# A change to a kernel

A Trainium2 kernel in raw Bass. Each change is traced through the code before it is run; then its result is given, and at the end why.

## The inputs

From the reference program:

~~~python
D_MODEL = 1024
BATCH = 1
SEQ = 512
DEPTH = 2
HEAD_DIM = 64
N_HEADS = 8
N_KV = 2
HPG = N_HEADS // N_KV
ATTN_W = N_HEADS * HEAD_DIM
KV_W = N_KV * HEAD_DIM
CONV_CH = D_MODEL - ATTN_W
CONV_W = 3
D_MIX = ATTN_W + CONV_CH
CMP_BLOCK = 32
CMP_STRIDE = 16
CMP_HIDDEN = 256
SEL_BLOCK = 64
SEL_TOPN = 16
WINDOW = 512
WIN_QBLOCK = 128
SEL_QCHUNK = 64
D_FF = 2816
N_EXPERTS = 8
TOP_K = 2
D_FF_EXPERT = 1408
N_DENSE = (DEPTH + 1) // 2
N_MOE = DEPTH // 2
ALPHA = (2 * DEPTH) ** 0.25
BETA = (8 * DEPTH) ** -0.25
LN_EPS = 1e-5
NEG = -1e30
FORCE = 1e9
SPLIT_WIDTHS = (ATTN_W, KV_W, KV_W, KV_W, KV_W, KV_W, KV_W, 3 * N_HEADS, CONV_CH, CONV_CH, CONV_CH)
D_IN = sum(SPLIT_WIDTHS)
DEPTH_2 = 1
D_RNN = 1024
RNN_BLOCKS = 8
RNN_BLOCK_W = D_RNN // RNN_BLOCKS
CONV_W_2 = 4
LRU_C = 8.0
HEAD_DIM_2 = 128
D_ATTN = N_HEADS * HEAD_DIM_2
ROT_DIM = HEAD_DIM_2 // 4
ROPE_THETA = 500000.0
DILATED_GROUPS = ((128, 1), (512, 4), (2048, 16))
NEG_INF = -1e30
D_IN_2 = sum(IN_WIDTHS)
def setup_inputs(seed=0):
    out = dict(first_inputs(seed))
    for name, value in second_inputs(seed + 1).items():
        if name != "x":
            out[name + "_2"] = value
    return out
def setup_inputs(seed=0):
    import zlib
    import numpy as np
    out = dict(_drawn_inputs(seed))
    spreads = {}
    factors = {'cmp_pos': 3.45,
     'cmp_b1': 8.0,
     'cmp_b2': 7.091,
     'g_norm_2': 8.0,
     'b_mod_2': 6.474,
     'b_gate_2': 42.957,
     'conv_b_2': 8.0,
     'b_a_2': 64.0,
     'b_x_2': 64.0,
     'g_final_2': 8.01}
    for name, (base, spread) in spreads.items():
        noise = np.random.default_rng([zlib.crc32(name.encode()), seed]).standard_normal(out[name].shape)
        drawn = base * np.exp(spread * noise) if base else spread * noise
        out[name] = jnp.asarray(drawn.astype(out[name].dtype))
    for name, factor in factors.items():
        out[name] = (out[name] * factor).astype(out[name].dtype)
    return out
~~~

## The kernel

This version passes the check below. Parts that the changes do not touch are left out, as marked.

~~~python
from contextlib import ExitStack, contextmanager
import numpy as np
import concourse.bass as bass
from concourse import mybir
F32 = mybir.dt.float32
F32R = mybir.dt.float32r
I32 = mybir.dt.int32
U32 = mybir.dt.uint32
ALU = mybir.AluOpType
ACT = mybir.ActivationFunctionType
AX = mybir.AxisListType
P = 128
S = 512
D = 1024
KT = D // P
ST = S // P
# ... lines 17 to 19 left out
HD = 64
# ... lines 21 to 32 left out
EXPERTS = 8
# ... lines 34 to 37 left out
RING = 3
# ... lines 39 to 44 left out
K_ID = 0
# ... lines 46 to 52 left out
K_STEP = K_TRI + P
K_ALL = K_STEP + EXPERTS
VECTORS = [("ln_in_g", 8), ("ln_in_b", 8), ("ln1_g", 16), ("ln1_b", 16), ("ln2_g", 16), ("ln2_b", 16),
           ("cmp_b1", 8), ("conv_w", 24), ("b2dup", DEPTH),
# ... lines 57 to 62 stand in the diff
    for name, rows in VECTORS:
        if name in FIRST_OF:
            stage, row = FIRST_OF[name], 0
        where[name] = stage * P + row
        row += rows
        assert row <= P
# ... lines 69 to 71 left out
    for name, rows in VECTORS:
        used[WHERE[name] // P] = WHERE[name] % P + rows
    return used
def vector_sources(a, name):
    v = a[name]
    if name == "cmp_pos":
        return v.rearrange("l v (t q) d -> (l v t) (q d)", q=2)
    if name in ("b_a_2", "b_x_2"):
        return v.rearrange("l k p -> (l k) p")
    form = {1: "(k p) -> k p", 2: "l (k p) -> (l k) p", 3: "l v (k p) -> (l v k) p"}[len(v.shape)]
    return v.rearrange(form, p=P)
WHERE = vector_places()
STAGE_ROWS = stage_rows()
# ... lines 85 to 114 left out
M_GATES = 6
# ... lines 116 to 133 left out
B2_O = B2_TAIL + 2 * KT
N_ALL = B2_O + KT
# ... lines 136 to 159 left out
class Lane:
    def __init__(self, eng, sem):
        self.eng, self.sem, self.n, self.turn = eng, sem, 0, 0
    def step(self, ins):
        ins.then_inc(self.sem, 1)
        self.n += 1
    def settle(self):
        self.eng.wait_ge(self.sem, self.turn + self.n)
# ... lines 168 to 176 left out
def build(nc, a, out):
    with ExitStack() as ctx:
        def sb(name, shape, dt=F32, stack=ctx):
            return stack.enter_context(nc.sbuf_tensor(name, shape, dt))
        def sem(name):
            return ctx.enter_context(nc.semaphore(name))
        def at(name, shape, place, dt=F32):
            return nc.alloc_sbuf_tensor_at(name, shape, dt, offset=place)
        bank = [ctx.enter_context(nc.psum_tensor(f"bank{b}", [P, 512], F32)) for b in range(8)]
# ... lines 186 to 190 left out
        cst = sb("cst", [P, K_ALL])
        par = sb("par", [P, 3 * P])
        at_h = nc.sbuf_base
        H = sb("H", [P, KT, S])
        at_hh = nc.sbuf_base
        HH = sb("HH", [P, KT, S], F32R)
        at_hl = nc.sbuf_base
        HL = sb("HL", [P, KT, S], F32R)
        mean_w = sb("mean_w", [P, P])
        eps = sb("eps", [P, 2])
        sq = sb("sq", [P, 2, S])
        rstd = sb("rstd", [P, S])
# ... lines 203 to 205 left out
        ident = cst[:, K_ID:K_ID + P]
        causal = cst[:, K_CAUSAL:K_CAUSAL + P]
# ... lines 208 to 213 stand in the diff
            GA = sb("GA", [P, ST, 3, HEADS], stack=s)
            KC = sb("KC", [P, GROUPS, NCMP], stack=s)
# ... lines 216 to 232 left out
            with ExitStack() as s2:
# ... lines 234 to 237 left out
                Z = sb("Z", [P, 2, 2], stack=s2)
# ... lines 239 to 280 left out
        before = at("before", [P, ST + 1, EXPERTS], small + 2688)
# ... lines 282 to 300 left out
        with ExitStack() as s:
            with ExitStack() as s2:
                XC = sb("XC", [P, KT, S], stack=s2)
# ... lines 304 to 306 left out
            with ExitStack() as s2:
                GH = sb("GH", [P, KT, S], F32R, stack=s2)
                RH = sb("RH", [P, KT, S], F32R, stack=s2)
                RL = sb("RL", [P, KT, S], F32R, stack=s2)
                GL = sb("GL", [P, KT, S], F32R, stack=s2)
            s.enter_context(nc.sbuf_tensor("three_places", [P, 3 * KT, S], F32))
            with ExitStack() as s2:
# ... lines 314 to 319 left out
                s2.enter_context(nc.sbuf_tensor("wa_place", [P, 2 * KT * P + S + 4], F32))
# ... lines 321 to 344 left out
            sig = [t2[:, 0, :], t2[:, 1, :], sq[:, 0, :], sq[:, 1, :]]
            with ExitStack() as s2:
# ... lines 347 to 355 stand in the diff
        tile_done = sem("tile_done")
        bank_free = [sem(f"bank_free{b}") for b in range(RING)]
        vec_step = sem("vec_step")
        act_step = sem("act_step")
        setup_done = sem("setup_done")
        par_T = sem("par_transposed")
        par_ready = sem("par_ready")
        c_ready = sem("c_act_ready")
        mod_landed = [sem(f"mod_landed{r}") for r in range(RING)]
        mod_summed = sem("mod_chunk_summed")
# ... lines 366 to 372 stand in the diff
        sq_ready = sem("sq_ready")
        sq_used = sem("sq_used")
        std_ready = sem("std_ready")
        rs_ready = sem("rs_ready")
        xn_ready = sem("xn_ready")
        h_ready = sem("h_ready")
        hh_ready = sem("hh_ready")
        hl_ready = sem("hl_ready")
# ... lines 381 to 470 left out
        t2_done = sem("t2_done")
# ... lines 472 to 478 stand in the diff
            c = WHERE[name] + k
            return par[:, c:c + 1]
        def slab(w, c):
            return w[:, c:c + P].rearrange("(k p) n -> p k n", p=P)
        def taken(eng, n):
            eng.wait_ge(bank_free[n % RING], n // RING + 1)
        def take(ins, n):
            ins.then_inc(bank_free[n % RING], 1)
        @block.sync
        def _(sp):
            def load(n, src, kt=KT):
                if not isinstance(n, int) or n >= RING:
                    sp.wait_ge(weights_split, n - (RING - 1))
                sp.dma_start(raw[slot][:, 0:kt, :], src).then_inc(raw_landed[slot], 16)
            def granule(g, owner):
                kind, s, j, i = ORDER[g]
                slot = g % GRAN
                if g >= GRAN:
                    sp.wait_ge(gran_split, g - GRAN + 1)
# ... lines 498 to 507 left out
                sp.dma_start(dst, src).then_inc(gran_landed[slot], 16)
            def slot_rows(s):
                sp.dma_start(xs[s % 2][:, :], x_rows[s * P:(s + 1) * P, :]).then_inc(xs_landed[s % 2], 16)
            def slot_out(s):
                sp.wait_ge(ys_ready, PRIMED + 2 * (s + 1))
                sp.dma_start(y_rows[s * P:(s + 1) * P, :], ys[s % 2][:, :]).then_inc(y_stored, 16)
            def experts_in():
                owner = [slice(e, e + 1) for e in range(EXPERTS)]
                sp.wait_ge(tile_done, BASE_FFN[1])
                for g in range(GRAN):
                    granule(g, owner[0])
                sp.wait_ge(x_scattered, 16 * 2 * ST)
                slot_rows(0)
                slot_rows(1)
                sp.wait_ge(owner_ready, 1)
# ... lines 523 to 525 left out
                for g in range(GRAN, len(ORDER)):
# ... lines 527 to 533 left out
                    if p == 11 and t + 2 < SLOTS:
                        sp.wait_ge(turn_done, 5 * t if t >= 1 else 2)
                        slot_rows(t + 2)
# ... lines 537 to 544 stand in the diff
                for t in range(4):
                    order += [C_CG + P * t, C_U + P * t, C_BG + P * t]
# ... lines 547 to 552 stand in the diff
                    load(n, slab(a["w_o"][l], k * P))
                if l == 1:
                    experts_in()
                    continue
                with sp.Fori(0, DENSE_PARTS) as e:
# ... lines 558 to 577 left out
            assert len(order) == N_ALL - BASE_2
            for k, (w, c) in enumerate(order):
# ... lines 580 to 588 stand in the diff
                pool.wait_ge(head_done, n + 1)
                pool.tensor_tensor(rest[slot][:, 0:kt, :], raw[slot][:, 0:kt, :], head[slot][:, 0:kt, :],
                                   ALU.subtract).then_inc(weights_split, 1)
# ... lines 592 to 630 left out
        def _(pe):
            def tile(n, hi, lo, kt=KT, cols=S, use=None, ready=None):
                static = n if isinstance(n, int) else use[0]
                slot = static % RING
                pe.wait_ge(weights_split, n + 1)
                if static >= RING:
                    pe.wait_ge(bank_free[slot], static // RING if isinstance(n, int) else use[1])
                last = None
                for k in range(kt):
                    if ready:
                        ready(k)
                    for w, act, first, final in ((head, hi, True, False), (head, lo, False, False),
                                                 (rest, hi, False, True)):
                        last = pe.matmul(bank[slot][:, 0:cols], w[slot][:, k, :], act[:, k, 0:cols],
                                         start=(k == 0 and first), stop=(k == kt - 1 and final))
                last.then_inc(tile_done, 1)
# ... lines 647 to 661 left out
            def tiles(n0, count, hi, lo, ready=None):
                done = 0
                if ready:
                    together(n0, hi, lo, ready)
                    done = 2
                turns_ = (count - done) // RING
                if turns_ > 1:
                    with pe.Fori(0, turns_) as i:
                        for j in range(RING):
                            n = n0 + done + j
                            tile(i * RING + n, hi, lo, use=(n, i + n // RING))
# ... lines 673 to 689 stand in the diff
                pe.wait_ge(mod_summed, MOD_CHUNKS)
                for i in range(N_MOD):
# ... lines 692 to 715 stand in the diff
                    for m in range(2):
                        b = bank[3 + 2 * kv + m]
# ... lines 718 to 723 left out
                tiles(n0 + M_GATES, 2, HH, HL)
# ... lines 725 to 753 left out
            def compressed_scores(l):
# ... lines 755 to 757 left out
                for t in range(HEADS // 2):
                    for i in range(ST):
                        c = (t * ST + i) * NCMP
                        for r in range(2):
                            rows = slice(HD * r, HD * r + HD)
# ... lines 763 to 850 left out
            def ffn():
                n0 = BASE_FFN[0]
                tiles(n0, 2 * PT, HH, HL, ready=lambda k: pe.wait_ge(hl_ready, KT + k + 1))
# ... lines 854 to 860 left out
                with pe.Fori(0, DENSE_PARTS - 1) as e:
                    down(e)
                    for j in range(2 * PT):
                        n = n0 + N_PART + j
                        tile(e * N_PART + n, HH, HL, use=(n, e * (N_PART // RING) + n // RING))
                down(DENSE_PARTS - 1)
                mean_of_sum(2)
                mod_columns()
                var(2)
# ... lines 870 to 876 stand in the diff
                    t, b = q // 2, q % 2
                    if q >= 6:
                        pe.wait_ge(ht_ready, q - 5)
                    for k in range(4):
                        last = pe.transpose(bank[q % 6][:, k * P:(k + 1) * P], H[:, 4 * b + k, t * P:(t + 1) * P], ident)
# ... lines 882 to 1015 left out
            def attention2():
# ... lines 1017 to 1032 left out
                def values_turned(h):
# ... lines 1034 to 1036 left out
                    for t in range(ST):
                        ins = pe.transpose(bank[3 + h % 2][:, t * P:(t + 1) * P], vh[:, t * P:(t + 1) * P], ident)
# ... lines 1039 to 1049 left out
                def turn(s):
# ... lines 1051 to 1053 left out
                    for k in range(s % ST + 1):
                        ins = pe.transpose(bank[5][:, k * P:(k + 1) * P], P2[:, s % 2, k * P:(k + 1) * P], ident)
                    ins.then_inc(t2_done, 1)
                def values(s):
# ... lines 1058 to 1061 left out
                    for k in range(i + 1):
                        ins = pe.matmul(bank[3 + h % 2][:, i * P:(i + 1) * P], V2[:, h % 2, k, :], PT2[:, k, :],
                                        start=(k == 0), stop=(k == i))
                    ins.then_inc(pv2_done, 1)
# ... lines 1066 to 1082 left out
            for kind, k in TAIL[3:]:
                if kind == "gate":
                    tile(B2_GATE[k], HH, HL)
                else:
# ... lines 1087 to 1111 stand in the diff
                        for d in range(2):
                            act.dma_start(stage[row + l:row + l + 1, st, d * HD:(d + 1) * HD],
                                          a["cmp_b2"][l, 0:1, :]).then_inc(sem_stage, 16)
                else:
                    act.dma_start(stage[row:row + rows, st, :], vector_sources(a, name)).then_inc(sem_stage, 16)
# ... lines 1117 to 1124 left out
            def make_head(n, kt=KT, use=None):
                static = n if use is None else use[0]
                slot = static % RING
                landed = 16 * (static // RING + 1) if use is None else use[1]
                act.wait_ge(raw_landed[slot], landed)
                if static >= RING:
                    act.wait_ge(tile_done, n - (RING - 1))
                act.activation(head[slot][:, 0:kt, :], raw[slot][:, 0:kt, :], ACT.Copy).then_inc(head_done, 1)
            def heads_ahead(first, count):
                for n in range(first + 2, first + count + 2):
                    if n < N_ALL:
                        make_head(n)
# ... lines 1137 to 1157 stand in the diff
                    act.wait_ge(gran_landed[slot], landed)
                    if not isinstance(g, int) or g >= GRAN:
                        act.wait_ge(gran_done, g - GRAN + 1)
                    act.activation(head_m[slot][:, 0:width], raw_m[slot][:, 0:width], ACT.Copy).then_inc(gran_head, 1)
                def turned(q, b, dst, chunks):
                    act.wait_ge(turn_done, q + 1)
                    act.activation(dst, bank[4 + b][:, 0:chunks * P].rearrange("p (c n) -> p c n", n=P), ACT.Copy) \
# ... lines 1165 to 1221 left out
                for q in range(2 * ST):
                    t, b = q // 2, q % 2
                    act.wait_ge(ht_done, q + 1)
                    act.activation(H_tok[:, t, b * 512:(b + 1) * 512], bank[q % 6][:, :], ACT.Copy).then_inc(ht_ready, 1)
# ... lines 1226 to 1228 left out
                for t in range(ST):
                    act.activation(H_tok[:, t, :], H_tok[:, t, :], ACT.Copy, scale=ALPHA).then_inc(h_scaled, 1)
# ... lines 1231 to 1243 left out
                for t in range(ST):
                    act.wait_ge(mix_ready, t + 1)
                    act.activation(bsd[:, t:t + 1], bmv[:, t, 1:2], ACT.Sqrt, bias=eps[:, 0:1]).then_inc(bstd_ready, 1)
                    act.wait_ge(bof_ready, t + 1)
                    act.activation(H_tok[:, t, :], H_tok[:, t, :], ACT.Identity, bias=bof[:, t:t + 1],
                                   scale=bsd[:, t:t + 1]).then_inc(norm_ready, 1)
                for k in [c for c in CHUNKS if c % 2 == 0]:
# ... lines 1251 to 1262 stand in the diff
                    act.wait_ge(tile_done, BASE_MIX[1])
                    act.wait_ge(x_zeroed, 16 * SLOTS)
                compression_weights(l)
                def keys(kind):
# ... lines 1267 to 1269 left out
                    lane.step(act.activation(K4[0:64, kind, 0, :], bank[n % RING][0:64, :], ACT.Copy))
                    take(act.activation(K4[64:128, kind, 1, :], bank[n % RING][64:128, :], ACT.Copy), n)
                    lane.settle()
                    taken(act, n)
                    for g in range(GROUPS):
                        rows, other = slice(64 * g, 64 * g + 64), slice(64 - 64 * g, 128 - 64 * g)
# ... lines 1276 to 1285 left out
                for kv in range(2):
                    for m in range(2):
                        j = 2 * kv + m
                        act.wait_ge(bsum_ready, 4 * l + j + 1)
                        act.activation(HG[:, kv, m, :], bank[3 + j][:, 0:2 * NCMP], ACT.Gelu_apprx_tanh,
                                       bias=bsum[:, j:j + 1]).then_inc(gelu_ready, 1)
# ... lines 1292 to 1308 left out
                def exps(s):
# ... lines 1310 to 1313 left out
                    for r in range(2):
                        act.activation(Psw[:, s % 2, r, 0:w], bank[3 + r][:, 0:w], ACT.Exp,
                                       bias=nb[:, s % 2, r:r + 1], accum_out=Z[:, s % 2, r:r + 1]).then_inc(exp_ready, 1)
# ... lines 1317 to 1358 left out
                def gate_up(e, after=None):
                    for j in range(PT):
# ... lines 1361 to 1366 left out
                        act.activation(UH[:, j, :], gu[:, j % 2, :], ACT.Copy).then_inc(uh_ready, 1)
# ... lines 1368 to 1390 left out
            squares(4, squares_in)
            act.wait_ge(norm_T, KT)
            make_head(B2_X)
            make_head(B2_X + 1)
            act.dma_start(WA[:, 0, :, :], a["w_a_2"][0].rearrange("k p n -> p k n")).then_inc(b2_landed, 16)
            act.dma_start(WA[:, 1, :, :], a["w_x_2"][0].rearrange("k p n -> p k n")).then_inc(b2_landed, 16)
# ... lines 1397 to 1403 stand in the diff
            act.activation(lamc[:, 1, :], lamc[:, 0, :], ACT.Exp, scale=-1.0).then_inc(lam_exp, 1)
            for j, o in enumerate((sinT, cosT)):
# ... lines 1406 to 1427 left out
            for k in range(KT):
                act.wait_ge(ix_ready, k + 1)
                act.activation(XC[:, k, :], R[:, k, :], ACT.Exp, scale=lamc[:, 6, k:k + 1]).then_inc(decay_ready, 1)
# ... lines 1431 to 1436 left out
            for k in range(KT):
                act.wait_ge(lru_q, k + 1)
                act.activation(R[:, k, :], R[:, k, :], ACT.Sqrt).then_inc(root_ready, 1)
# ... lines 1440 to 1459 left out
            def attention2():
# ... lines 1461 to 1472 left out
                def gate_in(k):
                    n = B2_GATE[k]
                    take(act.activation(sig[k % GATE_AHEAD], bank[n % RING][:, :], ACT.Sigmoid,
                                        bias=col("b_gate_2", KT + k)), n)
                def exps(s):
                    w = (s % ST + 1) * P
                    act.wait_ge(m2_ready, s + 1)
                    act.activation(P2[:, s % 2, 0:w], P2[:, s % 2, 0:w], ACT.Exp, bias=n2[:, s % 2:s % 2 + 1],
                                   scale=-1.0, accum_out=z2[:, s % 2:s % 2 + 1]).then_inc(e2_ready, 1)
                def turned(s):
# ... lines 1483 to 1486 left out
                    act.activation(PT2[:, 0:i + 1, :], bank[5][:, 0:(i + 1) * P].rearrange("p (k q) -> p k q", q=P),
                                   ACT.Copy).then_inc(pt2_ready, 1)
                def head_out(h):
                    act.wait_ge(u2_ready, h + KT + 1)
                    act.activation(RH[:, h, :], oz[:, :], ACT.Copy).then_inc(u2h_ready, 1)
# ... lines 1492 to 1517 left out
            for n, (kind, k) in enumerate(TAIL):
# ... lines 1519 to 1521 left out
                if kind == "gate":
                    act.wait_ge(tile_done, n + 1)
                    if k >= GATE_AHEAD:
                        taken(act, B2_ATT[k - GATE_AHEAD])
                    take(act.activation(sig[k % GATE_AHEAD], bank[n % RING][:, :], ACT.Sigmoid,
                                        bias=col("b_gate_2", KT + k)), n)
                    make_head(n + 3)
                else:
# ... lines 1530 to 1543 stand in the diff
            def step(ins):
                lane.step(ins)
                lane.settle()
            for primed in (u_ready,):
                dve.sem_inc(primed, PRIMED)
            dve.memset(mean_w[:, :], 1.0 / D).then_inc(setup_done, 1)
# ... lines 1550 to 1561 stand in the diff
                ins = dve.tensor_tensor(rstd[:, :], H[:, 0, :] if k == 1 else rstd[:, :], H[:, k, :], ALU.add)
                if k == KT - 1:
                    ins.then_inc(sum_ready, 1)
                else:
                    step(ins)
            def mod_chunk(c):
# ... lines 1568 to 1570 left out
                for k in range(1, KT):
                    ins = dve.scalar_tensor_tensor(out=out, in0=mod_raw[c % RING][:, k, :], scalar=c_act[:, k:k + 1],
                                                   in1=out, op0=ALU.mult, op1=ALU.add)
                    if k < KT - 1:
                        step(ins)
                ins.then_inc(mod_summed, 1)
            def mod_taken():
                dve.wait_ge(mod_done, 1)
# ... lines 1579 to 1591 stand in the diff
                    between()
                invert(L)
                for k in range(KT + 2):
                    if k < KT:
                        dve.tensor_tensor(H[:, k, :], H[:, k, :], rstd[:, :], ALU.mult).then_inc(xn_ready, 1)
                    if split_ and k >= 2:
# ... lines 1598 to 1604 stand in the diff
                    dve.wait_ge(tile_done, BASE_MIX[1])
                    dve.wait_ge(x_zeroed, 16 * SLOTS)
                step(dve.memset(A2[:, :, 2, :], 0.0))
                for kv in range(2):
                    c = WHERE["cmp_pos"] + (2 * l + kv) * CMP_PAIRS
                    step(dve.tensor_copy(A2[:, kv, 2, 0:CMP_PAIRS], par[:, c:c + CMP_PAIRS]))
                dve.wait_ge(dup_c, 64 * (l + 1))
                for kv in range(2):
                    for q in range(2):
                        rows = slice(64 * q, 64 * q + 64)
                        ins = dve.tensor_copy(A2[rows, kv, 0:2, :], K4[rows, kv, :, q:S:2])
                        if kv == 1 and q == 1:
                            ins.then_inc(a2_ready, 1)
# ... lines 1618 to 1623 left out
                for j in range(4):
                    dve.wait_ge(hid_done, 4 * l + j + 1)
                    dve.tensor_tensor(bsum[:, j:j + 1], bank[3 + j][:, 2 * NCMP:2 * NCMP + 1],
                                      col("cmp_b1", 4 * l + j), ALU.add).then_inc(bsum_ready, 1)
# ... lines 1628 to 1633 left out
                dve.tensor_scalar(KC[:, :, :], bank[7][:, 0:2 * NCMP].rearrange("p (g n) -> p g n", g=2),
                                  col("b2dup", l), None, ALU.add).then_inc(kcvc_ready, 1)
# ... lines 1636 to 1948 left out
            invert(4)
# ... lines 1950 to 1952 left out
            step(dve.scalar_tensor_tensor(out=modg[:, :], in0=mod[:, KT:2 * KT], scalar=1.0,
                                          in1=par[:, WHERE["g_norm_2"]:WHERE["g_norm_2"] + KT],
                                          op0=ALU.add, op1=ALU.mult))
            for k in range(KT):
# ... lines 1957 to 1963 stand in the diff
                dve.tensor_tensor(HL[:, k, :], IX[:, k, :], HH[:, k, :], ALU.subtract).then_inc(hl_ready, 1)
            dve.wait_ge(lam_exp, 1)
            step(dve.tensor_scalar(L8[3], L8[1], 2.0, None, ALU.add))
            step(dve.reciprocal(L8[3], L8[3]))
# ... lines 1968 to 1997 left out
            for k in range(KT):
# ... lines 1999 to 2001 left out
                for i in (1, 2, 3):
                    ins = dve.scalar_tensor_tensor(out=XC[:, k, :], in0=xpad[:, i:i + S], scalar=w[i],
# ... lines 2004 to 2041 left out
            def attention2():
# ... lines 2043 to 2072 left out
                def head_rest(h):
                    dve.wait_ge(u2h_ready, h + KT + 1)
                    dve.tensor_tensor(RL[:, h, :], oz[:, :], RH[:, h, :], ALU.subtract).then_inc(u2l_ready, 1)
# ... lines 2076 to 2100 left out
            for k in range(KT):
                n = B2_ATT[k]
                taken(dve, B2_GATE[k])
# ... lines 2104 to 2106 left out
                take(dve.tensor_tensor(P2[:, k % 2, :], sig[k % GATE_AHEAD], bank[n % RING][:, :], ALU.mult), n)
                taken(dve, n)
# ... lines 2109 to 2124 stand in the diff
        "conv_b_2", "w_a_2", "b_a_2", "w_x_2", "b_x_2", "lam_2", "w_out_rnn_2", "w_out_attn_2", "w_o_2",
        "g_final_2"]
def kernel(**inputs):
# ... lines 2128 to 2131 left out
    for name in _INS + ["consts"]:
# ... lines 2133 to 2140 left out
~~~

## The check

Each version is built for the chip and then run in the instruction-level simulator with its race detector on. The run must end, and the outputs must be finite and agree with the reference within bounds. A version can fail by a data race, a semaphore race, a deadlock, NaN or inf, wrong values, a read of memory that it has not written, or a refusal by the build. The simulator fills memory that was never written with NaN and refuses most reads of bytes that still belong to an earlier tile.

## Change 1, to the kernel above

~~~diff
--- before.py
+++ after.py
@@ -57,6 +57,7 @@
            ("g_norm_2", 8), ("b_mod_2", 24), ("b_gate_2", 16), ("conv_w_2", 32),
            ("conv_b_2", 8), ("b_a_2", 8), ("b_x_2", 8), ("lam_2", 8), ("g_final_2", 8), ("c_2", 8),
            ("cmp_pos", 64)]
+VECTORS_SP = 10
 FIRST_OF = {"g_norm_2": 1, "cmp_pos": 2}
 def vector_places():
     where, stage, row = {}, 0, 0
@@ -208,6 +209,10 @@
         with ExitStack() as s:
             x_tok = sb("x_tok", [P, ST, D], stack=s)
             stage = sb("stage", [P, 3, P], stack=s)
+            xst = sb("xst", [P, ST, 2, 6], stack=s)
+            xmv = sb("xmv", [P, ST, 2], stack=s)
+            xsd = sb("xsd", [P, ST], stack=s)
+            xof = sb("xof", [P, ST], stack=s)
         with ExitStack() as s:
             K4 = sb("K4", [P, 4, GROUPS, S], stack=s)
             V = sb("V", [P, 2, ST, P], stack=s)
@@ -347,9 +352,23 @@
                 ZS = sb("ZS", [P, KT, S], stack=s2)
         with ExitStack() as s:
             y_tok = sb("y_tok", [P, ST, D], stack=s)
+            fsd = sb("fsd", [P, ST], stack=s)
+            froot = sb("froot", [P, 1], stack=s)
         sem_cst = sem("constants_landed")
         sem_stage = sem("vectors_landed")
-        sem_x = sem("x_landed")
+        sem_id = sem("identity_landed")
+        sem_x = [sem(f"x_landed{t}") for t in range(ST)]
+        x_stats = sem("x_statistics_ready")
+        x_std = sem("x_std_ready")
+        x_off = sem("x_offset_ready")
+        x_even = sem("x_even_normed")
+        x_odd = sem("x_odd_normed")
+        fsq_ready = sem("final_square_ready")
+        fsq_used = sem("final_square_added")
+        hg_ready = sem("final_gained_ready")
+        fsum_done = sem("final_sums_done")
+        fstd_ready = sem("final_std_ready")
+        frs_ready = sem("final_rstd_ready")
         raw_landed = [sem(f"raw_landed{r}") for r in range(RING)]
         head_done = sem("head_done")
         weights_split = sem("weights_split")
@@ -366,7 +385,6 @@
         mod_done = sem("mod_columns_done")
         mod_ready = sem("mod_ready")
         x_T = sem("x_transposed")
-        y_ready = sem("y_ready")
         sum_ready = sem("sum_ready")
         mean_done = sem("mean_done")
         d_ready = sem("d_ready")
@@ -472,7 +490,8 @@
         pt2_ready = sem("pt2_ready")
         pv2_done = sem("pv2_done")
         y_T = sem("y_transposed")
-        y_ready2 = sem("y_tok_ready")
+        y_left = sem("y_left_ready")
+        y_right = sem("y_right_ready")
         y_out = sem("y_out")
         block = ctx.enter_context(nc.Block())
         def col(name, k):
@@ -537,8 +556,13 @@
                 while stored < SLOTS:
                     slot_out(stored)
                     stored += 1
-            sp.dma_start(cst[:, :], a["consts"]).then_inc(sem_cst, 16)
-            sp.dma_start(x_tok[:, :, :], a["x"].rearrange("b (t p) d -> p (b t) d", p=P)).then_inc(sem_x, 16)
+            for t in range(ST):
+                sp.dma_start(x_tok[:, t, :], a["x"][0, t * P:(t + 1) * P, :]).then_inc(sem_x[t], 16)
+                if t == 0:
+                    sp.dma_start(cst[:, 0:P], a["consts"][:, 0:P]).then_inc(sem_id, 16)
+            for name, rows in VECTORS[VECTORS_SP:]:
+                st, row = WHERE[name] // P, WHERE[name] % P
+                sp.dma_start(stage[row:row + rows, st, :], vector_sources(a, name)).then_inc(sem_stage, 16)
             for l in range(DEPTH):
                 w = a["w_in"][l]
                 order = [C_KC, C_VC] + [C_Q + P * t for t in range(4)] + [C_GATES, C_KS, C_KW, C_VS, C_VW]
@@ -547,6 +571,8 @@
                 for k, c in enumerate(order):
                     slot = (BASE_MIX[l] + k) % RING
                     load(BASE_MIX[l] + k, slab(w, c))
+                    if l == 0 and k == 1:
+                        sp.dma_start(cst[:, P:K_ALL], a["consts"][:, P:K_ALL]).then_inc(sem_cst, 16)
                 for k in range(KT):
                     n = BASE_MIX[l] + N_PROJ + k
                     slot = n % RING
@@ -580,9 +606,11 @@
                 slot = (BASE_2 + k) % RING
                 load(BASE_2 + k, slab(w, c))
             for t in range(ST):
-                sp.wait_ge(y_ready2, 2 * (t + 1))
-                sp.dma_start(out[0, t * P:(t + 1) * P, :], y_tok[:, t, :]).then_inc(y_out, 16)
-            sp.wait_ge(y_out, 16 * ST)
+                for b, ready in enumerate((y_left, y_right)):
+                    sp.wait_ge(ready, t + 1)
+                    sp.dma_start(out[0, t * P:(t + 1) * P, b * S:(b + 1) * S], y_tok[:, t, b * S:(b + 1) * S]) \
+                      .then_inc(y_out, 16)
+            sp.wait_ge(y_out, 16 * 2 * ST)
         @block.gpsimd
         def _(pool):
             def split(n, slot, kt):
@@ -673,17 +701,12 @@
                     done += turns_ * RING
                 for j in range(done, count):
                     tile(n0 + j, hi, lo)
-            def mean(L, ready):
-                for k in range(KT):
-                    ready(k)
-                    last = pe.matmul(bank[3][:, :], mean_w[:, :], H[:, k, :], start=(k == 0), stop=(k == KT - 1))
-                last.then_inc(mean_done, 1)
             def mean_of_sum(L):
                 pe.wait_ge(sum_ready, L)
                 pe.matmul(bank[3][:, :], mean_w[:, :], rstd[:, :], start=True, stop=True).then_inc(mean_done, 1)
             def var(L):
                 for k in range(KT):
-                    pe.wait_ge(sq_ready, KT * L + k + 1)
+                    pe.wait_ge(sq_ready, KT * (L - 1) + k + 1)
                     pe.matmul(bank[4][:, :], mean_w[:, :], sq[:, k % 2, :], start=(k == 0),
                               stop=(k == KT - 1)).then_inc(sq_used, 1)
             def mod_columns():
@@ -692,24 +715,23 @@
                     last = pe.matmul(bank[5][:, i:i + 1], mod_sum[:, i * P:(i + 1) * P], ones[:, 0:1],
                                      start=True, stop=True)
                 last.then_inc(mod_done, 1)
-            pe.wait_ge(sem_cst, 16)
+            pe.wait_ge(sem_id, 16)
             pe.wait_ge(sem_stage, 16 * STAGED)
-            pe.wait_ge(setup_done, 4)
             for r, rows in enumerate(STAGE_ROWS):
                 last = pe.transpose(bank[7][:, r * P:r * P + rows], stage[0:rows, r, :], cst[0:rows, K_ID:K_ID + rows])
             last.then_inc(par_T, 1)
-            pe.wait_ge(sem_x, 16)
-            for k in range(KT):
-                if k >= 2:
-                    pe.wait_ge(y_ready, k - 1)
-                for t in range(ST):
-                    last = pe.transpose(bank[5 + k % 2][:, t * P:(t + 1) * P], x_tok[:, t, k * P:(k + 1) * P], ident)
-                last.then_inc(x_T, 1)
-            mean(0, lambda k: pe.wait_ge(y_ready, k + 1))
-            var(0)
+            pe.wait_ge(par_ready, 3)
+            for t in range(ST):
+                pe.wait_ge((x_even, x_odd)[t % 2], t // 2 + 1)
+                for k in range(KT):
+                    ins = pe.transpose(bank[k][:, t * P:(t + 1) * P], x_tok[:, t, k * P:(k + 1) * P], ident)
+                    if t == ST - 1:
+                        ins.then_inc(x_T, 1)
+            pe.wait_ge(sem_cst, 16)
+            pe.wait_ge(setup_done, 4)
             def mixer(l):
                 n0 = BASE_MIX[l]
-                tiles(n0, M_GATES, HH, HL, ready=lambda k: pe.wait_ge(hl_ready, KT * 2 * l + k + 1))
+                tiles(n0, M_GATES, HH, HL, ready=lambda k: pe.wait_ge(hl_ready, KT * 2 * l + max(k, 1) + 1))
                 pe.wait_ge(w1_landed, 16 * 7 * (l + 1))
                 pe.wait_ge(a2_ready, l + 1)
                 for kv in range(2):
@@ -870,7 +892,7 @@
             def router():
                 pe.wait_ge(rw_landed, 16)
                 for k in range(KT):
-                    pe.wait_ge(h_ready, 3 * KT + k + 1)
+                    pe.wait_ge(h_ready, 2 * KT + k + 1)
                     last = pe.matmul(bank[6][0:EXPERTS, :], rw[:, k, :], H[:, k, :], start=(k == 0), stop=(k == KT - 1))
                 last.then_inc(lg_done, 1)
                 def tokens(q):
@@ -1087,25 +1109,44 @@
                     pe.wait_ge(u2l_ready, 2 * KT)
                     tile(B2_ATT[k], RH, RL)
             pe.wait_ge(u2l_ready, 3 * KT)
-            tiles(B2_O, KT, GH, GL)
-            var(5)
+            def final_turn(t, k, b):
+                return pe.transpose(bank[b][:, k % 4 * P:(k % 4 + 1) * P], H[:, k, t * P:(t + 1) * P], ident)
+            late = [(B2_O + j) % RING for j in (5, 6, 7)]
+            for k in range(KT):
+                tile(B2_O + k, GH, GL)
+                if k >= 1:
+                    pe.wait_ge(hg_ready, k)
+                    for t in range(2):
+                        final_turn(t, k - 1, 3 + 2 * t + (k - 1) // 4)
+            taken(pe, B2_O + KT - 3)
+            for k in range(4):
+                final_turn(2, k, late[0])
+            for k in range(4):
+                final_turn(3, k, 7)
+            taken(pe, B2_O + KT - 2)
+            for k in range(4, KT - 1):
+                final_turn(2, k, late[1])
+            pe.wait_ge(hg_ready, KT)
+            for t in range(2):
+                final_turn(t, KT - 1, 4 + 2 * t)
+            final_turn(2, KT - 1, late[1])
+            taken(pe, B2_O + KT - 1)
+            pe.wait_ge(fsq_used, KT - 1)
             for t in range(ST):
-                for b in range(2):
-                    q = 2 * t + b
-                    pe.wait_ge(xn_ready, 6 * KT)
-                    if q >= 2:
-                        pe.wait_ge(y_ready2, q - 1)
-                    for k in range(4):
-                        last = pe.transpose(bank[5 + b][:, k * P:(k + 1) * P],
-                                            H[:, 4 * b + k, t * P:(t + 1) * P], ident)
-                    last.then_inc(y_T, 1)
+                last = pe.matmul(bank[late[2]][:, t:t + 1], rstd[:, t * P:(t + 1) * P], mean_w[:, 0:1], start=True,
+                                 stop=True)
+            last.then_inc(fsum_done, 1)
+            pe.wait_ge(fstd_ready, 1)
+            for k in range(4, KT):
+                last = final_turn(3, k, late[2])
+            last.then_inc(y_T, 1)
         @block.scalar
         def _(act):
             lane = Lane(act, act_step)
             for primed in (ys_ready,):
                 act.sem_inc(primed, PRIMED)
             act.sem_inc(y_stored, 32)
-            for name, rows in VECTORS:
+            for name, rows in VECTORS[:VECTORS_SP]:
                 st, row = WHERE[name] // P, WHERE[name] % P
                 if name == "b2dup":
                     for l in range(DEPTH):
@@ -1137,21 +1178,22 @@
             def squares(L, ready):
                 for k in range(KT):
                     ready(k)
-                    if KT * L + k >= 2:
-                        act.wait_ge(sq_used, KT * L + k - 1)
+                    n = KT * (L - 1) + k
+                    if n >= 2:
+                        act.wait_ge(sq_used, n - 1)
                     act.activation(sq[:, k % 2, :], H[:, k, :], ACT.Square).then_inc(sq_ready, 1)
             def root(L, e):
-                act.wait_ge(sq_used, KT * (L + 1))
+                act.wait_ge(sq_used, KT * L)
                 act.activation(rstd[:, :], bank[4][:, :], ACT.Sqrt, bias=eps[:, e:e + 1]).then_inc(std_ready, 1)
             def layer_norm(L, g, b, row, split_=True):
-                squares(L, lambda k: act.wait_ge(d_ready, KT * L + k + 1))
+                squares(L, lambda k: act.wait_ge(d_ready, KT * (L - 1) + k + 1))
                 root(L, 0)
                 for k in range(KT):
-                    act.wait_ge(xn_ready, KT * L + k + 1)
+                    act.wait_ge(xn_ready, KT * (L - 1) + k + 1)
                     act.activation(H[:, k, :], H[:, k, :], ACT.Identity, bias=col(b, row + k),
                                    scale=col(g, row + k)).then_inc(h_ready, 1)
                     if split_:
-                        act.wait_ge(h_ready, KT * L + k + 1)
+                        act.wait_ge(h_ready, KT * (L - 1) + k + 1)
                         act.activation(HH[:, k, :], H[:, k, :], ACT.Copy).then_inc(hh_ready, 1)
             def experts():
                 def split_head(g, slot, landed, width):
@@ -1251,12 +1293,21 @@
                     act.wait_ge(norm_T, CHUNKS.index(k) + 1)
                     act.activation(H[:, k, :], bank[k][:, :], ACT.Identity, bias=col("ln2_b", KT + k),
                                    scale=col("ln2_g", KT + k)).then_inc(h_even, 1)
+            act.wait_ge(setup_done, 4)
+            act.wait_ge(x_stats, ST)
+            act.activation(xsd[:, :], xmv[:, :, 1], ACT.Sqrt, bias=eps[:, 0:1]).then_inc(x_std, 1)
+            act.wait_ge(x_off, 1)
+            for t in range(1, ST, 2):
+                act.activation(x_tok[:, t, :], x_tok[:, t, :], ACT.Identity, bias=xof[:, t:t + 1],
+                               scale=xsd[:, t:t + 1]).then_inc(x_odd, 1)
             make_head(0)
             make_head(1)
             act.wait_ge(par_ready, 3)
-            act.wait_ge(setup_done, 4)
+            for k in range(KT):
+                act.wait_ge(x_T, k + 1)
+                act.activation(HH[:, k, :], bank[k][:, :], ACT.Identity, bias=col("ln_in_b", k),
+                               scale=col("ln_in_g", k)).then_inc(hh_ready, 1)
             act.activation(c_act[:, :], par[:, WHERE["c_2"]:WHERE["c_2"] + KT], ACT.Silu).then_inc(c_ready, 1)
-            layer_norm(0, "ln_in_g", "ln_in_b", 0)
             for l in range(DEPTH):
                 n0 = BASE_MIX[l]
                 if l == 1:
@@ -1397,7 +1448,7 @@
             act.dma_start(posi[:, :], a["positions_2"].broadcast_to((P, S))).then_inc(b2_landed, 16)
             root(4, 1)
             for k in range(KT):
-                act.wait_ge(xn_ready, 4 * KT + k + 1)
+                act.wait_ge(xn_ready, 3 * KT + k + 1)
                 act.activation(HH[:, k, :], t2[:, k % 2, :], ACT.Identity, bias=mod[:, k:k + 1],
                                scale=modg[:, k:k + 1]).then_inc(hh_ready, 1)
             act.wait_ge(lam_abs, 1)
@@ -1530,14 +1581,24 @@
                     make_head(n + 3)
                     act.wait_ge(u2_ready, 2 * KT + k + 1)
                     act.activation(GH[:, k, :], P2[:, k % 2, :], ACT.Copy).then_inc(u2h_ready, 1)
-            for n in range(B2_O, N_ALL - 3):
-                make_head(n + 3)
-            squares(5, lambda k: taken(act, B2_O + k))
-            root(5, 1)
-            for q in range(2 * ST):
-                t, b = q // 2, q % 2
-                act.wait_ge(y_T, q + 1)
-                act.activation(y_tok[:, t, b * S:(b + 1) * S], bank[5 + b][:, :], ACT.Copy).then_inc(y_ready2, 1)
+            act.activation(froot[:, :], eps[:, 1:2], ACT.Sqrt)
+            for k in range(KT):
+                n = B2_O + k
+                if n + 3 < N_ALL:
+                    make_head(n + 3)
+                taken(act, n)
+                if k >= 2:
+                    act.wait_ge(fsq_used, k - 1)
+                act.activation(sq[:, k % 2, :], H[:, k, :], ACT.Square).then_inc(fsq_ready, 1)
+                act.activation(H[:, k, :], H[:, k, :], ACT.Identity, scale=col("g_final_2", k)).then_inc(hg_ready, 1)
+            act.wait_ge(fsum_done, 1)
+            act.activation(fsd[:, :], bank[(B2_O + KT - 1) % RING][:, 0:ST], ACT.Sqrt, bias=eps[:, 1:2]) \
+               .then_inc(fstd_ready, 1)
+            act.wait_ge(frs_ready, 1)
+            late = [(B2_O + j) % RING for j in (5, 6, 7)]
+            for t, b in enumerate((3, 5, late[0], 7)):
+                act.activation(y_tok[:, t, 0:S], bank[b][:, :], ACT.Identity, scale=fsd[:, t:t + 1]) \
+                   .then_inc(y_left, 1)
         @block.vector
         def _(dve):
             lane = Lane(dve, vec_step)
@@ -1550,12 +1611,38 @@
             dve.memset(eps[:, 0:1], LN_EPS).then_inc(setup_done, 1)
             dve.memset(eps[:, 1:2], RMS_EPS).then_inc(setup_done, 1)
             dve.memset(ones[:, :], 1.0).then_inc(setup_done, 1)
-            dve.wait_ge(par_T, 1)
-            for r, rows in enumerate(STAGE_ROWS):
-                dve.tensor_copy(par[:, r * P:r * P + rows], bank[7][:, r * P:r * P + rows]).then_inc(par_ready, 1)
-            for k in range(KT):
-                dve.wait_ge(x_T, k + 1)
-                dve.tensor_copy(H[:, k, :], bank[5 + k % 2][:, :]).then_inc(y_ready, 1)
+            for t in range(ST):
+                dve.wait_ge(sem_x[t], 16)
+                for b in range(2):
+                    lane.step(dve.bn_stats(xst[:, t, b, :], x_tok[:, t, b * S:(b + 1) * S]))
+                lane.settle()
+                dve.bn_aggr(xmv[:, t, :], xst[:, t, :, :]).then_inc(x_stats, 1)
+            dve.wait_ge(x_std, 1)
+            step(dve.reciprocal(xsd[:, :], xsd[:, :]))
+            step(dve.scalar_tensor_tensor(out=xof[:, :], in0=xmv[:, :, 0], scalar=-1.0, in1=xsd[:, :],
+                                          op0=ALU.mult, op1=ALU.mult))
+            dve.sem_inc(x_off, 1)
+            for t in range(0, ST, 2):
+                dve.tensor_scalar(x_tok[:, t, :], x_tok[:, t, :], xsd[:, t:t + 1], xof[:, t:t + 1], ALU.mult, ALU.add) \
+                   .then_inc(x_even, 1)
+                if t == 0:
+                    dve.wait_ge(par_T, 1)
+                    for r, rows in enumerate(STAGE_ROWS):
+                        dve.tensor_copy(par[:, r * P:r * P + rows], bank[7][:, r * P:r * P + rows]) \
+                           .then_inc(par_ready, 1)
+            dve.wait_ge(par_ready, 3)
+            for k in range(KT + 1):
+                if k < KT:
+                    dve.wait_ge(x_T, k + 1)
+                    lane.step(dve.tensor_scalar(H[:, k, :], bank[k][:, :], col("ln_in_g", k), col("ln_in_b", k),
+                                                ALU.mult, ALU.add))
+                if k >= 1:
+                    if k == KT:
+                        lane.settle()
+                    dve.wait_ge(vec_step, lane.n - (1 if k < KT else 0))
+                    dve.wait_ge(hh_ready, k)
+                    dve.tensor_tensor(HL[:, k - 1, :], H[:, k - 1, :], HH[:, k - 1, :], ALU.subtract) \
+                       .then_inc(hl_ready, 1)
             def summed(k):
                 if k == 0:
                     return
@@ -1579,13 +1666,13 @@
                 dve.tensor_tensor(mod[:, :], bank[5][:, 0:N_MOD],
                                   par[:, WHERE["b_mod_2"]:WHERE["b_mod_2"] + N_MOD], ALU.add).then_inc(mod_ready, 1)
             def centre(L):
-                dve.wait_ge(mean_done, L + 1)
+                dve.wait_ge(mean_done, L)
                 for k in range(KT):
                     dve.tensor_tensor(H[:, k, :], H[:, k, :], bank[3][:, :], ALU.subtract).then_inc(d_ready, 1)
             def invert(L):
-                dve.wait_ge(std_ready, L + 1)
+                dve.wait_ge(std_ready, L)
                 dve.reciprocal(rstd[:, :], rstd[:, :]).then_inc(rs_ready, 1)
-                dve.wait_ge(rs_ready, L + 1)
+                dve.wait_ge(rs_ready, L)
             def layer_norm(L, split_=True, between=None):
                 centre(L)
                 if between:
@@ -1598,7 +1685,6 @@
                         dve.wait_ge(hh_ready, KT * L + k - 1)
                         dve.tensor_tensor(HL[:, k - 2, :], H[:, k - 2, :], HH[:, k - 2, :], ALU.subtract) \
                            .then_inc(hl_ready, 1)
-            layer_norm(0)
             def mixer(l):
                 n0 = BASE_MIX[l]
                 if l == 1:
@@ -1957,7 +2043,7 @@
                 if k >= 2:
                     dve.wait_ge(hh_ready, 3 * KT + k - 1)
                 dve.tensor_tensor(t2[:, k % 2, :], H[:, k, :], rstd[:, :], ALU.mult).then_inc(xn_ready, 1)
-                dve.wait_ge(xn_ready, 4 * KT + k + 1)
+                dve.wait_ge(xn_ready, 3 * KT + k + 1)
                 step(dve.tensor_scalar(IX[:, k, :], t2[:, k % 2, :], modg[:, k:k + 1], mod[:, k:k + 1],
                                        ALU.mult, ALU.add))
                 dve.wait_ge(hh_ready, 3 * KT + k + 1)
@@ -2109,16 +2195,29 @@
                 dve.tensor_tensor(P2[:, k % 2, :], P2[:, k % 2, :], M[:, k, :], ALU.add).then_inc(u2_ready, 1)
                 dve.wait_ge(u2h_ready, 2 * KT + k + 1)
                 dve.tensor_tensor(GL[:, k, :], P2[:, k % 2, :], GH[:, k, :], ALU.subtract).then_inc(u2l_ready, 1)
+            def squared(k):
+                dve.wait_ge(fsq_ready, k + 1)
+                dve.tensor_tensor(rstd[:, :], sq[:, 0, :] if k == 1 else rstd[:, :], sq[:, k % 2, :], ALU.add) \
+                   .then_inc(fsq_used, 1)
+                dve.wait_ge(fsq_used, k)
             for k in range(KT):
                 n = B2_O + k
                 dve.wait_ge(tile_done, n + 1)
                 take(dve.scalar_tensor_tensor(out=H[:, k, :], in0=bank[n % RING][:, :],
                                               scalar=mod[:, 2 * KT + k:2 * KT + k + 1], in1=H[:, k, :],
                                               op0=ALU.mult, op1=ALU.add), n)
-            invert(5)
-            for k in range(KT):
-                dve.scalar_tensor_tensor(out=H[:, k, :], in0=H[:, k, :], scalar=col("g_final_2", k), in1=rstd[:, :],
-                                         op0=ALU.mult, op1=ALU.mult).then_inc(xn_ready, 1)
+                if k >= 2:
+                    squared(k - 1)
+            squared(KT - 1)
+            dve.wait_ge(fstd_ready, 1)
+            dve.reciprocal(fsd[:, :], fsd[:, :]).then_inc(frs_ready, 1)
+            dve.wait_ge(frs_ready, 1)
+            late = [(B2_O + j) % RING for j in (5, 6, 7)]
+            for t, b in enumerate((4, 6, late[1], late[2])):
+                if t == ST - 1:
+                    dve.wait_ge(y_T, 1)
+                dve.tensor_scalar(y_tok[:, t, S:2 * S], bank[b][:, :], fsd[:, t:t + 1], None, ALU.mult) \
+                   .then_inc(y_right, 1)
 _INS = ["x", "ln_in_g", "ln_in_b", "w_in", "cmp_pos", "cmp_w1", "cmp_b1", "cmp_w2", "cmp_b2", "conv_w", "w_o",
         "ln1_g", "ln1_b", "ln2_g", "ln2_b", "ffn_wg", "ffn_wu", "ffn_wd", "moe_router", "moe_wg", "moe_wu",
         "moe_wd", "c_2", "positions_2", "g_norm_2", "w_mod_2", "b_mod_2", "w_in_2", "b_gate_2", "conv_w_2",
~~~

### Trace

1. Hunks in order.
- `VECTORS_SP = 10` splits the list of stage vectors.
- New `xst`, `xmv`, `xsd`, `xof` follow `stage`; new `fsd`, `froot` follow `y_tok`.
- `sem_x` becomes four semaphores; `sem_id` and statistics and final semaphores are added; `y_ready`, `y_ready2` go.
- SP: x by rows, identity first, the remaining vectors, the rest of `cst` after weight load 1, output in eight halves.
- PE: `mean(0)`, `var(0)` go; x is transposed into banks 0 to 7; new tail over banks 3 to 7 and the ring.
- ACT and DVE: token statistics, HH and H from the banks, L counts shifted by one, new final RMS norm.

2. Stage loads. The names before the diff's context line number nine (`ln_in_g` to `b2dup`), so index 9 is `g_norm_2`. ACT keeps `b2dup` with its special branch; SP gets `b_mod_2` to `cmp_pos`, none needing it. The DMA set is unchanged, so `16 * STAGED` still counts all of it. `STAGED` itself is left out.

3. Constants. The par transposes and x transposes use only columns 0 to 127, covered by `sem_id`. The rest lands under `sem_cst`, which PE awaits before `mixer(0)`. Consumers of causal masks come after tiles, so they inherit that wait. The second DMA writes columns from P on, disjoint from those being read.

4. x statistics. For each t DVE waits `sem_x[t]`, steps two `bn_stats` of 512, settles, then `bn_aggr` adds 1 to `x_stats`. ACT waits `setup_done` 4 and `x_stats` 4, so `eps` and `xmv` exist. DVE waits `x_std`, then two settled steps on `xsd` and `xof`, then `sem_inc(x_off)`. A sequencer increment could fire early, but `step` settles on an engine-attached increment first.

5. Can the opening deadlock? DVE raises `x_even` for t=0, then waits `par_T`. PE raises `par_T` after only `sem_id` and `sem_stage`. DVE copies three pieces, `par_ready` reaches 3, and PE starts. t=0 needs even 1, t=1 odd 1, t=2 even 2, t=3 odd 2; two increments exist of each. The waits run in one direction.

6. Bank 7 holds the par columns until copied; `pe.wait_ge(par_ready, 3)` precedes its reuse. DVE also waits `par_ready` 3 before using `col`, closing its own read-after-write.

7. HH, H, HL. On the last t, transpose k raises `x_T`. ACT and DVE both wait `x_T` k+1 and both read `bank[k]`, with no order between them. Nothing is written then, so no value can change through a memory race. The Trainium skill's PSUM page does say that on the chip simultaneous ScalarE and VectorE reads of one bank and quadrant collide. Whether the simulator raises that for two reads is not shown; this remains the riskiest access. PE may meanwhile write `bank[k+1]`, another bank.

8. HL at k=1: `lane.n - 1` covers H[0] and excludes the step for H[1]; at k=8 `settle` covers H[7]. Each also waits `hh_ready` k. The first PE pair may overwrite banks 0 and 1: at k=0 the wait is `max(0,1)+1` = 2, so both readers of both banks have ended. The third tile follows the pair that waited up to 8, freeing bank 2 and the others.

9. Shifted counts. Old uses of `sq_used`, `d_ready`, `xn_ready`, `std_ready` started at L=0; now L=1 starts at 0. RMS at L=4 has 24 earlier squares and `xn_ready`, matching `3 * KT`. `h_ready` for the router has L=1 and L=2 behind it, 16. `hh_ready` still gets 8 at the start, so DVE's `KT * L + k - 1` and the RMS 24 remain right. `mean_done` gets its first increment at L=1 from `mean_of_sum`.

10. Reused bytes. The new input scratch is followed in the next scope by K4 and V. x_tok is 16384 bytes and stage 1536, so scratch starts at 17920, inside V's range. Its reads all precede `x_even`/`x_odd`, then PE, then tiles. ACT reaches `compression_weights(0)` only after `x_T` 8.

11. `froot` just behind `fsd`, which starts at y_tok + 16384: the scope starting with XC and then GH shares the place if the stack returns to its base, so `froot` meets RH[:,0]. ACT writes it after `u2_ready` 3·KT, hence after DVE consumed the last attention tile; RH has no later reader. y_tok meets GH, but is written only after `fsum_done`, behind all O tiles.

12. Final ring. At ACT k=0, `make_head(B2_O+3)` waits for tile B2_O, then `taken`. At k=2 it waits `fsq_used` 1, raised by `squared(1)`, which DVE runs at k=2 after `fsq_ready` 2. At k=7 it needs 6, from `squared(6)` at DVE k=7. Does PE block it? After tile k PE awaits `hg_ready` k, ACT iterations 0 to k-1, needing only tiles through k-1. No cycle. `squared(1)` reads both sq halves; sq[0] is rewritten at k=2 only afterwards. Each sum awaits its own `fsq_used`.

13. In-place gain: ACT's Square reads H[k] before Identity overwrites it. ScalarE's queue is strict FIFO and Square only reads `H[k]`, but no wait stands between the two. `hg_ready` then feeds PE.

14. Final banks. t=0 uses 3 and 4, t=1 uses 5 and 6; t=2 uses late[0], late[1]; t=3 uses 7 and late[2]. Each late bank is preceded by `taken`. H[0..6] is covered by the loop's `hg_ready` 7, H[7] by 8. Sums use late[2] columns 0 to 3 after `fsq_used` 7; `rstd` slice transposed times `mean_w[:,0:1]` gives mean square per token. ACT reads it, and PE waits `fstd_ready` before overwriting late[2].

15. ACT reads 3, 5, late[0], 7; DVE 4, 6, late[1], late[2], the last after `y_T`. All other transposes precede `fsum_done` in PE order. `fsd` is reciprocated after ACT's write, and both users await `frs_ready`. Output has eight DMAs, 128, matching `16 * 2 * ST`. Four `y_left` and four `y_right` increments match.

16. Operands: transposes are fp32 with fp32 PSUM, per-partition scalars are [P,1], and DMA touches SBUF only. Semaphores grow by 15; the printed lines do not suggest running out.

17. Forecast: no order, count or value fault was found. The riskiest access is the paired read of `bank[k]`, closed for data by `x_T` k+1 before and `hl_ready` after. A pass is likely, with a bank conflict as the alternative.

Verdict before the run: it passes the check (chance of passing: 73 in 100).

### Result

The version failed with a data race.

~~~text
PsumBankConflict: PSUM bank conflict (core 0): Activation READ(bank0) and the earlier DVE READ(bank0) both use PSUM bank 0, partitions 0-31, and nothing orders them: the earlier instruction is DVE instruction #24 and engine Activation is only synchronized with DVE instructions through #23.
Prior Instruction I-12666 : DVE TensorScalarPtr wait:S[x_transposed]>=1 out=[dt.float32@H_set:[[4096, 128], [1, 512]]] in=[dt.float32@bank0_set:[[512, 128], [1, 512]], dt.float32@par_set:[[384, 128], [1, 1]], dt.float32@par_set+8:[[384, 128], [1, 1]]] op0=AluOpType.mult reverse0=False op1=AluOpType.add reverse1=False apply_transpose=False is_tensor_scalar_addr=False is_scalar_tensor_tensor=False is_tensor_tensor_scan=False negate_second_output=False  update:S[vec_step]++1
Current Instruction I-10115 : ACT Activation wait:S[x_transposed]>=1 out=[dt.float32r@HH_set:[[4096, 128], [1, 512]]] in=[dt.float32@bank0_set:[[512, 128], [1, 512]], dt.float32@par_set+8:[[384, 128], [1, 1]], dt.float32@par_set:[[384, 128], [1, 1]], 0] func=ActivationFunctionType.Identity  update:S[hh_ready]++1
~~~

## Trying a fix

Step 7 found it: `bank0` is read by DVE #24, the `tensor_scalar` into `H`, and by I-10115, the activation into `HH`; both wait only `x_transposed` 1, and Activation knows DVE through #23. A repair can order each bank's two readers; DVE already awaits `hh_ready`.

~~~diff
--- before.py
+++ after.py
@@ -1635,4 +1635,5 @@
                 if k < KT:
                     dve.wait_ge(x_T, k + 1)
+                    dve.wait_ge(hh_ready, k + 1)
                     lane.step(dve.tensor_scalar(H[:, k, :], bank[k][:, :], col("ln_in_g", k), col("ln_in_b", k),
                                                 ALU.mult, ALU.add))
~~~

DVE reads `bank[k]` only after ACT's read of it raised `hh_ready` to k + 1. ACT's loop waits only for `x_T`, so no cycle arises, and no count changes. PE still waits for `hl_ready` 2 before banks 0 and 1 and 8 before the rest. The final reads use distinct banks. The risk is a second fault hidden behind this stop, in the shifted counts or the new tail, where left-out lines take part. Chance of passing: 77 in 100.

The patched version passed the check.

The pass confirms that the added wait orders the two readers and that no later fault the check finds was hidden. It is a cure, not shown on a chip, where the patched version was not run. DVE's read of a bank no longer overlaps ACT's read of that bank; ACT may still run ahead. Both of the forecast's `hl_ready` waits, 2 before banks 0 and 1 and 8 before the rest, rest on the left-out `together`, which calls `ready`. No other place to mend shows.

## Why change 1 failed

The deciding rule, on the Trainium skill's PSUM page, is that two engines may not access one bank and quadrant at once, even when both only read. Before the change DVE alone read the banks of x, and ACT made `HH` from `H` in SBUF. A chip could be harmed too, if the two reads overlap: that page measured ScalarE-read against VectorE-read as `PSUM_COLLISION`, with wrong data in colliding reads.

The trace in hindsight. Step 7 found the pair and cited the chip rule, but said "Nothing is written then, so no value can change through a memory race" and left open whether the checker objects.

That sentence goes against the page it cites, which includes reads against reads and reports wrong values from them. The two identical waits on `x_T`, k + 1, already decided the case.

Step 17 repeated the error: "closed for data by `x_T` k+1 before and `hl_ready` after". `x_T` releases both readers together, and `hl_ready` only holds PE back from the next write, so neither separates ACT from DVE. The patched version passed once a wait separated them.

Step 15 holds: there ACT and DVE do read different banks.

To carry over. When two engines both access one PSUM bank in the same quadrant of 32 partitions, look for an order between the two accesses; a semaphore that releases both gives none, and the absence of a write does not make them safe.
